# A change to a kernel

A Trainium2 kernel in Tile. Each change is traced through the code before it is run; then its result is given, and at the end why.

## The inputs

From the reference program:

~~~python
D_MODEL = 2048
BATCH = 1
SEQ = 256
DEPTH = 1
D_MIX = D_MODEL
D_RG = D_MIX // 2
D_S5 = D_MIX - D_RG
RG_HEADS = 16
RG_HEAD_DIM = D_RG // RG_HEADS
RG_CONV_W = 4
RG_C = 8.0
S5_GROUP = 16
S5_GROUPS = D_S5 // S5_GROUP
S5_STATE = 64
DT_MIN = 1e-3
DT_MAX = 1e-1
D_FF = 3 * D_MODEL
FFN_CONV_W = 3
EPS = 1e-6
D_IN = 2 * D_RG + D_S5
kernel_name = "hymba_style_rglru_s5_convffn_block"
_first_inputs = setup_inputs
_narrow_inputs = setup_inputs
~~~

The reference program's inputs, by name, type and shape:

~~~text
x: float32 [1, 256, 2048]
norm1_g: float32 [1, 2048]
w_in: float32 [1, 2048, 3072]
rg_conv_w: float32 [1, 4, 1024]
rg_conv_b: float32 [1, 1024]
rg_wa: float32 [1, 16, 64, 64]
rg_ba: float32 [1, 1024]
rg_wi: float32 [1, 16, 64, 64]
rg_bi: float32 [1, 1024]
rg_lambda: float32 [1, 1024]
s5_log_dt: float32 [1, 64]
s5_a_re: float32 [1, 64, 64]
s5_a_im: float32 [1, 64, 64]
s5_b_re: float32 [1, 64, 64, 16]
s5_b_im: float32 [1, 64, 64, 16]
s5_c_re: float32 [1, 64, 16, 64]
s5_c_im: float32 [1, 64, 16, 64]
s5_d: float32 [1, 1024]
s5_w_glu: float32 [1, 1024, 1024]
s5_b_glu: float32 [1, 1024]
out_norm_rg_g: float32 [1, 1024]
out_norm_s5_g: float32 [1, 1024]
w_out: float32 [1, 2048, 2048]
norm2_g: float32 [1, 2048]
ffn_w_up: float32 [1, 2048, 12288]
ffn_conv_w: float32 [1, 3, 12288]
ffn_conv_b: float32 [1, 12288]
ffn_w_down: float32 [1, 6144, 2048]
final_norm_g: float32 [2048]
~~~

## The kernel

This version passes the check below.

~~~python
import math
from contextlib import ExitStack
import concourse.bass as bass
import concourse.tile as tile
from concourse import mybir
from concourse._compat import with_exitstack
F32 = mybir.dt.float32
F32R = mybir.dt.float32r
I32 = mybir.dt.int32
AF = mybir.ActivationFunctionType
ALU = mybir.AluOpType
P = 128
D = 2048
T = 256
DH = 1024
FF = 6144
EPS = 1e-6
KX = D // P
KH = DH // P
KF = FF // P
NST = 32
BL = 4
NB = T // BL
NX, NY = 8, 8
KC = 8
ORDER = """
U0 U1 U2 P0 U3 P1 U4 P2 U5 P3 B0 X0 T0 U6 P4 T1 U7 P5 T2
S0 P6 S1 P7 B1 K0 S2 N0 T3 S3 K1 S4 Y0 N1 T4 S5 K2 S6 Y1 N2 T5 S7 K3
G0 Y2 N3 T6 G1 K4 G2 Y3 N4 T7 G3 K5 G4 F0 Y4 N5 G5 F1 K6 G6 F2 Y5 N6 G7 F3 K7
W0 W1 R0 E0 Y6 N7 E1 Z0 W2 E2 Z1 W3 E3 Y7 Z2 W4 E4 Z3 W5 E5 F4 Z4 W6 E6 F5 Z5 W7 E7 F6 Z6
W8 E8 W9 E9 W10 E10 W11 E11 W12 E12 W13 E13 W14 E14 W15 E15 F7 Z7
L0 L1 L2 L3 L4 L5 L6 L7 Q0 V0 V1 V2 V3 V4 V5 V6 V7 V8 V9 V10 V11 V12 V13 V14 V15
"""
HEAD = (0, 1, 16, 2)
XV = (1, 3)
HEAD_LOADS = "a0 b0 c0 d0 x1 w1 p w2 x2 w3 x3 w4 w5 w6 w7"
MAGIC = 12582912.0
LOG2E = 1.4426950408889634
LN2_HI = 0.693359375
LN2_LO = -2.12194440054690583e-4
PI = math.pi
def _top(v, bits):
    e = math.floor(math.log2(abs(v))) + 1
    q = 2.0 ** (bits - e)
    return math.trunc(v * q) / q
PI_A = _top(PI, 11)
PI_B = _top(PI - PI_A, 11)
PI_C = PI - PI_A - PI_B
_COLS = [
    ("g1", KX), ("g2", KX), ("gf", KX),
    ("rcw", 4 * KH), ("rcb", KH), ("rba", KH), ("rbi", KH),
    ("s5d", KH), ("bglu", KH), ("grg", KH), ("gs5", KH),
    ("fcw", 3 * 2 * KF), ("fcb", 2 * KF),
    ("logdt", NST), ("lam", KH), ("are", NST), ("aim", NST),
    ("step", NX + NY), ("ident", P),
]
COL = {}
_n = 0
for _name, _w in _COLS:
    COL[_name] = (_n, _w)
    _n += _w
NCOL = _n
@with_exitstack
def block_kernel(ctx, tc, a, out):
    nc = tc.nc
    V, S, G, PE = nc.vector, nc.scalar, nc.gpsimd, nc.tensor
    cpool = ctx.enter_context(tc.tile_pool(name="cpool", bufs=1))
    wpool = ctx.enter_context(tc.tile_pool(name="wpool", bufs=3))
    work = ctx.enter_context(tc.tile_pool(name="work", bufs=2))
    psm = ctx.enter_context(tc.tile_pool(name="psm", bufs=4, space=bass.MemoryType.PSUM))
    ps1 = ctx.enter_context(tc.tile_pool(name="ps1", bufs=1, space=bass.MemoryType.PSUM))
    par = cpool.tile([P, NCOL], F32, name="par")
    S.dma_start(par[:, :KX], a["par"][:, :KX])
    def col(name, i=0, n=1):
        o = COL[name][0] + i
        return par[:, o:o + n]
    ident = col("ident", 0, P)
    ones = cpool.tile([P, P], F32, name="ones")
    G.memset(ones, 1.0)
    eps_t = cpool.tile([P, 1], F32, name="eps_t")
    G.memset(eps_t, EPS)
    hpi_t = cpool.tile([P, 1], F32, name="hpi_t")
    G.memset(hpi_t, PI / 2)
    ADD = V
    WIDE = "FDAWVL"
    WB = 2
    PB = 2
    TB = 3
    WARM = 12
    CUT, CUT_END = 4, 3
    PRI = 400
    U2E = nc.sync
    def keep(tag, shape=(P, T), dt=F32):
        return cpool.tile(list(shape), dt, tag=tag, name=tag)
    last_fn = []
    def fn(out, src, func, **kw):
        ins = S.activation(out, src, func, **kw).ins
        if last_fn:
            tc.add_manual_dep(ins, last_fn[0].name, mybir.DependencyInfo(
                mybir.DependencyClass.NoSync, mybir.DependencyReason.DATA), reason="table order")
        last_fn[:] = [ins]
    due = []
    def later(n, fn):
        due.append([n, fn])
    def flush(all_=False):
        for d in list(due):
            d[0] -= 1
            if d[0] <= 0 or all_:
                due.remove(d)
                d[1]()
    def load(src, ot, kc):
        raw = wpool.tile([P, KC, P], F32, tag="raw", name="raw", bufs=4)
        nc.sync.dma_start(raw, src[ot, kc])
        return raw
    def w_parts():
        wh = wpool.tile([P, KC, P], F32R, tag="wh", name="wh")
        wl = wpool.tile([P, KC, P], F32R, tag="wl", name="wl")
        return wh, wl
    pieces = [1]
    def part(raw, wh, wl, k=slice(0, KC)):
        S.copy(wh[:, k, :], raw[:, k, :])
        n = (k.stop - k.start) // pieces[0]
        for i in range(k.start, k.stop, n):
            V.tensor_tensor(wl[:, i:i + n, :], raw[:, i:i + n, :], wh[:, i:i + n, :].bitcast(F32), ALU.subtract)
    def step(ps, wide, wh, wl, kk, x, first, last):
        if wide:
            PE.matmul(ps, lhsT=wh[:, kk, :], rhs=x, start=first, stop=False)
        else:
            PE.matmul(ps[:, 0, :], lhsT=wh[:, kk, :], rhs=x[:, 0, :], start=first, stop=False)
            PE.matmul(ps[:, 0, :], lhsT=wh[:, kk, :], rhs=x[:, 1, :], start=False, stop=False)
        PE.matmul(ps[:, 0, :], lhsT=wl[:, kk, :], rhs=x[:, 0, :], start=False, stop=last)
    def total(ps, wide):
        if not wide:
            return ps[:, 0, :]
        t = work.tile([P, T], F32, tag="t", name="t")
        S.copy(t, ps[:, 1, :])
        V.tensor_tensor(t, t, ps[:, 0, :], ALU.add)
        return t
    def product(src, ot, kcs, xs, wide=False):
        ps = psm.tile([P, 2, T], F32, tag="main", name="ps")
        n = len(kcs) * KC
        j = 0
        for kc in kcs:
            raw = load(src, ot, kc)
            wh, wl = w_parts()
            part(raw, wh, wl)
            for kk in range(KC):
                step(ps, wide, wh, wl, kk, xs[j], j == 0, j == n - 1)
                j += 1
        flush()
        return ps
    def split(pool, tag, src, gcol, e=None, **kw):
        x = pool.tile([P, 2, T], F32R, tag=tag, name="sp", **kw)
        h, l = x[:, 0, :], x[:, 1, :]
        if gcol is None:
            S.copy(h, src)
            V.tensor_tensor(l, src, h.bitcast(F32), ALU.subtract)
        else:
            if e is V:
                V.tensor_scalar(h, src, gcol, None, ALU.mult)
            else:
                S.activation(h, src, AF.Copy, scale=gcol)
            V.scalar_tensor_tensor(l, src, gcol, h.bitcast(F32), ALU.mult, ALU.subtract)
        return x
    def rstd(parts_, dim, tag):
        ss = ps1.tile([P, 2], F32, tag="tp", name="ss")
        for h in range(2):
            for i, acc in enumerate(parts_):
                PE.matmul(ss[:, h:h + 1], lhsT=acc[:, P * h:P * h + P], rhs=ones[:, 0:1],
                          start=(i == 0), stop=(i == len(parts_) - 1))
        s = work.tile([P, 2], F32, tag="rs", name="rs")
        fn(s, ss, AF.Sqrt, bias=eps_t, scale=1.0 / dim)
        V.reciprocal(s, s)
        b = ps1.tile([P, T], F32, tag="tp", name="rb")
        for h in range(2):
            PE.matmul(b[:, P * h:P * h + P], lhsT=s[:, h:h + 1].to_broadcast([P, P]), rhs=ident, start=True, stop=True)
        r = keep(tag)
        S.copy(r, b)
        return b, r
    def rstd_direct(acc, dim, tag):
        ss = ps1.tile([P, T], F32, tag="tp", name="ss")
        PE.matmul(ss, lhsT=ones, rhs=acc, start=True, stop=True)
        r = keep(tag)
        fn(r, ss, AF.Sqrt, bias=eps_t, scale=1.0 / dim)
        V.reciprocal(r, r)
        return r
    def add_sq(acc, src, first):
        if first:
            S.activation(acc, src, AF.Square)
        else:
            q = work.tile([P, T], F32, tag="sq", name="sq", bufs=3)
            S.activation(q, src, AF.Square)
            G.tensor_tensor(acc, acc, q, ALU.add)
    fn(work.tile([P, 1], F32, tag="rs", name="sqrt_set"), eps_t, AF.Sqrt)
    wz = ps1.tile([P, P], F32, tag="y", name="wz")
    for _ in range(WARM):
        PE.matmul(wz, lhsT=ones, rhs=ones, start=True, stop=True)
    xq, xs = [], []
    raw0 = {}
    for name in HEAD_LOADS.split():
        if name == "p":
            nc.sync.dma_start(par[:, KX:], a["par"][:, KX:])
            continue
        i, (o, n) = int(name[1:]), {"x": (0, 4), "w": (0, 8), "a": (0, 2), "b": (2, 2), "c": (0, 4), "d": (4, 4)}[name[0]]
        if name[0] in "xab":
            if o == 0:
                xq.append(keep(f"xq{i}", (P, 4, T)))
            nc.sync.dma_start(xq[i][:, o:o + n, :], a["xT"][:, 4 * i + o:4 * i + o + n, :])
        else:
            if o == 0:
                raw0[i] = wpool.tile([P, KC, P], F32, tag="raw", name="raw", bufs=4)
            nc.sync.dma_start(raw0[i][:, o:o + n, :], a["w_in"][HEAD[i % len(HEAD)], i // len(HEAD), :, o:o + n, :])
    def x_split(k):
        xs.append(split(cpool, f"x{k}", xq[k // 4][:, k % 4, :], col("g1", k), V if k in XV else S))
    with ExitStack() as ph:
        mix = ph.enter_context(tc.tile_pool(name="mix", bufs=1))
        mw = ph.enter_context(tc.tile_pool(name="mw", bufs=2))
        early = {c: psm.tile([P, 2, T], F32, tag="main", name="ps") for c in HEAD}
        acc1 = mix.tile([P, 4, T], F32, tag="e4", name="acc1")
        for i in range(2 * len(HEAD)):
            kc, ci = divmod(i, len(HEAD))
            ps = early[HEAD[ci]]
            wh, wl = w_parts()
            n = KC // 2 if ci == 0 else KC
            for r in range(0, KC, n):
                ks = range(KC * kc + r, KC * kc + r + n)
                if ci == 0:
                    x_split(ks[0])
                part(raw0[i], wh, wl, slice(r, r + n))
                if ci == 0:
                    for k in ks[1:]:
                        x_split(k)
                    t = ks[0] // 4
                    q = mix.tile([P, 4, T], F32, tag=("tau", "q4")[t % 2], name="q") if t else acc1
                    S.activation(q, xq[t], AF.Square)
                    if t:
                        (V if t == 3 else G).tensor_tensor(acc1, acc1, q, ALU.add)
                for k in ks:
                    step(ps, "A" in WIDE, wh, wl, k % KC, xs[k], k == 0, k == KX - 1)
        with tc.high_priority(offset=PRI):
            for n in (2, 1):
                V.tensor_tensor(acc1[:, :n, :], acc1[:, :n, :], acc1[:, n:2 * n, :], ALU.add)
            rstd1 = rstd_direct(acc1[:, 0, :], D, "rstd1")
        pieces[0] = CUT
        ahead = tc.high_priority(offset=PRI)
        ahead.__enter__()
        room = [mw.tile([P, 2 * T], F32, tag=t, name="room", bufs=WB) for t in ("wa", "wb", "wx", "wa", "wb", "wx")]
        places = {}
        def tl(n, nm, dt=F32):
            if nm in ("r4", "m4sp", "m8sp"):
                return mix.tile([P, n], dt, name=nm)
            if nm not in places:
                i = len(places)
                places[nm] = room[i // 12][:, 40 * (i % 12):40 * (i % 12) + 40]
            t = places[nm][:, :n]
            return t if dt == F32 else t.bitcast(dt)
        def stt(e, out, x, c, y, op0, op1):
            if e is V:
                V.scalar_tensor_tensor(out, x, c, y, op0, op1)
            else:
                t = tl(NST + KH, "between")[:, :out.shape[1]]
                G.tensor_scalar(t, x, c, None, op0)
                G.tensor_tensor(out, t, y, op1)
        def exp_parts(e, x, n, tag):
            def part_(nm, dt=F32):
                return tl(NST + KH, tag + nm, dt)[:, :n]
            xc, kf, f, p = (part_(nm) for nm in ("x", "k", "f", "p"))
            k1, k2 = (part_(nm) for nm in ("k1", "k2"))
            i1, i2 = (part_(nm, I32) for nm in ("i1", "i2"))
            f2, f4, pa, pb_, pc_ = (part_(nm) for nm in ("f2", "f4", "a", "b", "c"))
            e.tensor_scalar(xc, x, 120.0, -180.0, ALU.min, ALU.max)
            e.tensor_scalar(kf, xc, LOG2E, MAGIC, ALU.mult, ALU.add)
            e.tensor_scalar(kf, kf, MAGIC, None, ALU.subtract)
            stt(e, f, kf, -LN2_HI, xc, ALU.mult, ALU.add)
            stt(e, f, kf, -LN2_LO, f, ALU.mult, ALU.add)
            e.tensor_tensor(f2, f, f, ALU.mult)
            e.tensor_scalar(p, f, 1.0 / 5040, 1.0 / 720, ALU.mult, ALU.add)
            e.tensor_scalar(pa, f, 1.0 / 120, 1.0 / 24, ALU.mult, ALU.add)
            e.tensor_scalar(pb_, f, 1.0 / 6, 0.5, ALU.mult, ALU.add)
            stt(e, pc_, f2, 1.0 / 40320, p, ALU.mult, ALU.add)
            e.tensor_tensor(f4, f2, f2, ALU.mult)
            e.tensor_tensor(pa, pa, f2, ALU.mult)
            e.tensor_tensor(p, pc_, f4, ALU.mult)
            e.tensor_tensor(pa, pa, pb_, ALU.add)
            e.tensor_tensor(p, p, pa, ALU.add)
            e.tensor_tensor(p, p, f2, ALU.mult)
            e.tensor_tensor(p, p, f, ALU.add)
            e.tensor_scalar(k1, kf, 0.5, MAGIC, ALU.mult, ALU.add)
            e.tensor_scalar(k1, k1, MAGIC, None, ALU.subtract)
            e.tensor_tensor(k2, kf, k1, ALU.subtract)
            for kk, ii in ((k1, i1), (k2, i2)):
                e.tensor_scalar(kk, kk, -127.0, 127.0, ALU.max, ALU.add)
                e.tensor_scalar(ii, kk, 8388608.0, None, ALU.mult)
            return p, i1.bitcast(F32), i2.bitcast(F32)
        nE = NST + KH
        lamc = col("lam", 0, KH)
        e_in = tl(nE, "e_in")
        V.tensor_copy(e_in[:, 0:NST], col("logdt", 0, NST))
        V.tensor_scalar(e_in[:, NST:nE], lamc, -1.0, None, ALU.mult)
        V.tensor_tensor(e_in[:, NST:nE], e_in[:, NST:nE], lamc, ALU.min)
        p0, s0, s1 = exp_parts(G, e_in, nE, "d")
        ex = tl(nE, "ex")
        stt(G, ex, p0, 1.0, s0, ALU.add, ALU.mult)
        G.tensor_tensor(ex, ex, s1, ALU.mult)
        dt = ex[:, 0:NST]
        wexp = ex[:, NST:nE]
        are, aim = col("are", 0, NST), col("aim", 0, NST)
        xre, th = tl(NST, "xre"), tl(NST, "th")
        G.tensor_tensor(xre, are, dt, ALU.mult)
        G.tensor_tensor(th, aim, dt, ALU.mult)
        kt = tl(NST, "kt")
        G.tensor_scalar(kt, th, 1.0 / (2 * PI), MAGIC, ALU.mult, ALU.add)
        G.tensor_scalar(kt, kt, MAGIC, 2.0, ALU.subtract, ALU.mult)
        for c in (PI_A, PI_B, PI_C):
            stt(G, th, kt, -c, th, ALU.mult, ALU.add)
        G.tensor_scalar(th, th, 3.1415925, -3.1415925, ALU.min, ALU.max)
        sn, sh = tl(NST, "sn"), tl(NST, "sh")
        fn(sn, th, AF.Sin)
        fn(sh, th, AF.Sin, scale=0.5)
        hi, lo, turn, thq = tl(NST, "hi"), tl(NST, "lo"), tl(NST, "turn"), tl(NST, "thq")
        G.tensor_copy(thq.rearrange("p (c g h) -> p c g h", g=2, h=2), th.rearrange("p (c h g) -> p c g h", g=2, h=2))
        G.tensor_scalar(turn, thq, BL / (2 * PI), None, ALU.mult)
        G.tensor_scalar(hi, thq, BL / (2 * PI), 6144.0, ALU.mult, ALU.add)
        G.tensor_scalar(hi, hi, 6144.0, None, ALU.subtract)
        stt(G, lo, hi, -PI_A * 2 / BL, thq, ALU.mult, ALU.add)
        stt(G, lo, hi, -PI_B * 2 / BL, lo, ALU.mult, ALU.add)
        stt(G, lo, hi, -PI_C * 2 / BL, lo, ALU.mult, ALU.add)
        G.tensor_scalar(lo, lo, BL / (2 * PI), None, ALU.mult)
        xc, xs_ = (mix.tile([P, NST, NX + NY], F32, name=t) for t in ("xc", "xs"))
        q, n = xs_, xc
        steps = col("step", 0, NX + NY).unsqueeze(1).to_broadcast([P, NST, NX + NY])
        def wide(v):
            return v.unsqueeze(2).to_broadcast([P, NST, NX + NY])
        V.tensor_tensor(n, wide(turn), steps, ALU.mult)
        V.tensor_scalar(n, n, MAGIC, None, ALU.add)
        V.tensor_scalar(n, n, MAGIC, None, ALU.subtract)
        V.tensor_tensor(q, wide(hi), steps, ALU.mult)
        V.tensor_tensor(q, q, n, ALU.subtract)
        V.tensor_tensor(n, wide(lo), steps, ALU.mult)
        V.tensor_tensor(q, q, n, ALU.add)
        V.tensor_scalar(q, q, 0.5, -0.5, ALU.min, ALU.max)
        S.activation(n, q, AF.Abs)
        def sines():
            fn(xs_, q, AF.Sin, scale=6.283185)
            fn(xc, n, AF.Sin, scale=-6.283185, bias=hpi_t)
        pr, r0, r1 = exp_parts(V, xre, NST, "r")
        rad, em1, sc = tl(NST, "rad"), tl(NST, "em1"), tl(NST, "sc")
        V.scalar_tensor_tensor(rad, pr, 1.0, r0, ALU.add, ALU.mult)
        V.tensor_tensor(rad, rad, r1, ALU.mult)
        V.tensor_tensor(em1, pr, r0, ALU.mult)
        V.tensor_tensor(em1, em1, r1, ALU.mult)
        V.tensor_tensor(sc, r0, r1, ALU.mult)
        V.scalar_tensor_tensor(em1, sc, -1.0, em1, ALU.add, ALU.add)
        r4, rr = tl(NST, "r4"), tl(NST, "rr")
        V.tensor_tensor(rr, rad, rad, ALU.mult)
        rr = rr.rearrange("p (c h g) -> p c g h", g=2, h=2)
        V.tensor_tensor(r4.rearrange("p (c g h) -> p c g h", g=2, h=2), rr, rr, ALU.mult)
        cm1, cs = tl(NST, "cm1"), tl(NST, "cs")
        V.scalar_tensor_tensor(cm1, sh, -2.0, sh, ALU.mult, ALU.mult)
        V.tensor_scalar(cs, cm1, 1.0, None, ALU.add)
        are_, aim_ = (mix.tile([P, BL - 1, NST], F32, name=t) for t in ("ar", "ai"))
        (ar3, ar2, abr), (ai3, ai2, mim) = ([t[:, e, :] for e in range(BL - 1)] for t in (are_, aim_))
        mre, t1, t2 = tl(NST, "mre"), tl(NST, "t1"), tl(NST, "t2")
        V.tensor_tensor(mre, em1, cs, ALU.mult)
        V.tensor_tensor(mre, mre, cm1, ALU.add)
        V.tensor_tensor(mim, rad, sn, ALU.mult)
        V.tensor_tensor(abr, rad, cs, ALU.mult)
        den = tl(NST, "den")
        V.tensor_tensor(den, are, are, ALU.mult)
        V.tensor_tensor(t1, aim, aim, ALU.mult)
        V.tensor_tensor(den, den, t1, ALU.add)
        V.reciprocal(den, den)
        def times(ore, oim, xre_, xim_, yre, yim, t):
            V.tensor_tensor(ore, xre_, yre, ALU.mult)
            V.tensor_tensor(t[0], xim_, yim, ALU.mult)
            V.tensor_tensor(oim, xre_, yim, ALU.mult)
            V.tensor_tensor(t[1], xim_, yre, ALU.mult)
            V.tensor_tensor(ore, ore, t[0], ALU.subtract)
            V.tensor_tensor(oim, oim, t[1], ALU.add)
        times(ar2, ai2, abr, mim, abr, mim, (t1, t2))
        times(ar3, ai3, ar2, ai2, abr, mim, (t1, t2))
        fr, fi, nfr, ft = (mix.tile([P, BL, NST], F32, name=t) for t in ("fr", "fi", "nfr", "ft"))
        fre, fim = fr[:, BL - 1, :], fi[:, BL - 1, :]
        V.tensor_tensor(fre, mre, are, ALU.mult)
        V.tensor_tensor(t1, mim, aim, ALU.mult)
        V.tensor_tensor(fre, fre, t1, ALU.add)
        V.tensor_tensor(fre, fre, den, ALU.mult)
        V.tensor_tensor(fim, mim, are, ALU.mult)
        V.tensor_tensor(t2, mre, aim, ALU.mult)
        V.tensor_tensor(fim, fim, t2, ALU.subtract)
        V.tensor_tensor(fim, fim, den, ALU.mult)
        times(fr[:, :BL - 1, :], fi[:, :BL - 1, :], are_, aim_,
              *(v.unsqueeze(1).to_broadcast([P, BL - 1, NST]) for v in (fre, fim)),
              (nfr[:, :BL - 1, :], ft[:, :BL - 1, :]))
        V.tensor_scalar(nfr, fr, -1.0, None, ALU.mult)
        ahead.__exit__(None, None, None)
        pads = []
        for i in range(PB):
            shapes = ("bp", [P, 2, 4, 32]), ("cp", [P, BL, 2, 4, 32]), ("cb", [P, BL - 1, P]), ("dec", [P, 4, NB])
            pads.append([mix.tile(sh, F32, name=f"{t}{i}") for t, sh in shapes])
            for t in pads[i]:
                G.memset(t, 0.0)
        def s5_tables(c):
            sn_t = mw.tile([P, 4, NB], F32, tag="sn_t", name="sn_t", bufs=TB)
            cs_t = mw.tile([P, 4, NB], F32, tag="cs_t", name="cs_t", bufs=TB)
            t4 = slice(4 * c, 4 * c + 4)
            xc_, xs4 = (v[:, t4, :NX].unsqueeze(3).to_broadcast([P, 4, NX, NY]) for v in (xc, xs_))
            yc_, ys4 = (v[:, t4, NX:].unsqueeze(2).to_broadcast([P, 4, NX, NY]) for v in (xc, xs_))
            for o, f, g, op in ((cs_t, xc_, xs4, ALU.subtract), (sn_t, xs4, xc_, ALU.add)):
                m = mw.tile([P, 4, NB], F32, tag="tm", name="tm", bufs=1)
                G.tensor_tensor(o.rearrange("p s (a b) -> p s a b", a=NX), f, yc_, ALU.mult)
                G.tensor_tensor(m.rearrange("p s (a b) -> p s a b", a=NX), g, ys4, ALU.mult)
                G.tensor_tensor(o, o, m, op)
            return cs_t, sn_t
        def s5_mats(c):
            pk = mw.tile([P, 2, 2, 4, 16], F32, tag="pk", name="pk")
            bp, cp, cbs, dec = pads[c % PB]
            nc.sync.dma_start(pk, a["s5p"][c, :, :256])
            nc.sync.dma_start(cp[:, BL - 1], a["s5p"][c, :, 256:])
            bre, bim, cre, cim = (pk[:, k // 2, k % 2] for k in range(4))
            st4 = slice(4 * c, 4 * c + 4)
            S.copy(dec[:, :, 1:], r4[:, st4].unsqueeze(2).to_broadcast([P, 4, NB - 1]))
            ball = mw.tile([P, 2, 4, 16, BL], F32, tag="ball", name="ball", bufs=1)
            sh = [P, 4, BL, 16]
            fr4, fi4, nf4 = (f[:, :, st4].rearrange("p k i -> p i k").unsqueeze(3).to_broadcast(sh) for f in (fr, fi, nfr))
            br4, bi4 = (b.unsqueeze(2).to_broadcast(sh) for b in (bre, bim))
            for m, (f1, x1, x2_) in enumerate(((fr4, br4, bi4), (nf4, bi4, br4))):
                m1, m2 = (mw.tile(sh, F32, tag=t, name=t, bufs=1) for t in ("m1", "m2"))
                G.tensor_tensor(m1, x1, f1, ALU.mult)
                G.tensor_tensor(m2, x2_, fi4, ALU.mult)
                G.tensor_tensor(ball[:, m].rearrange("p i c k -> p i k c"), m1, m2, ALU.subtract)
            sh = [P, BL - 1, 4, 16]
            ar4, ai4 = (v[:, :, st4].unsqueeze(3).to_broadcast(sh) for v in (are_, aim_))
            cr4, ci4 = (v.unsqueeze(1).to_broadcast(sh) for v in (cre, cim))
            for m, (x1, x2_, op) in enumerate(((cr4, ci4, ALU.subtract), (ci4, cr4, ALU.add))):
                m1, m2 = (mw.tile(sh, F32, tag=t, name=t, bufs=1) for t in ("m1", "m2"))
                G.tensor_tensor(m1, x1, ar4, ALU.mult)
                G.tensor_tensor(m2, x2_, ai4, ALU.mult)
                for h in range(2):
                    rp = slice(64 * h, 64 * h + 64)
                    G.tensor_tensor(cp[rp, :BL - 1, m, :, 16 * h:16 * h + 16], m1[rp], m2[rp], op)
            for h in range(2):
                rp = slice(64 * h, 64 * h + 64)
                S.copy(bp[rp, :, :, 16 * h:16 * h + 16], ball[rp, :, :, :, BL - 1])
            tp = ps1.tile([P, 2, 2, P], F32, tag="tp", name="tp")
            for m in range(2):
                for h in range(2):
                    PE.transpose(tp[:, m, h, :], ball[:, m, 2 * h:2 * h + 2].rearrange("p g c k -> p (g c k)"), ident)
            bt = mw.tile([P, 2, 2, P], F32, tag="bt", name="bt")
            S.copy(bt, tp)
            cb = ps1.tile([P, BL - 1, 32], F32, tag="tp", name="cb")
            for m in range(2):
                for i in range(4):
                    PE.matmul(cb[32 * i:32 * i + 32], lhsT=bp[:, m, i, :], rhs=cp[:, 1:, m, i, :],
                              start=m == 0, stop=m == 1)
            for i in range(4):
                rp = slice(32 * i, 32 * i + 32)
                S.copy(cbs[rp, :, rp], cb[rp])
            u4 = mw.tile([P, 2, 2, NB], F32, tag="u4", name="u4")
            for i in range(4):
                for m in range(2):
                    r, g = 32 * i + 16 * m, 64 * (i % 2)
                    U2E.dma_start(u4[g:g + 64, i // 2, m, :], us[c][r:r + 16])
            return bt, u4, dec, cbs, cp
        def s5_scan(c, cs_t, sn_t, bt, u4, dec):
            bk = ps1.tile([P, 2, 2 * T], F32, tag="bu", name="bu")
            for m in range(2):
                for h in range(2):
                    o = NB * (2 * m + h)
                    for g in range(2):
                        for hd in range(2):
                            rows, cols = slice(64 * g, 64 * g + 64), slice(64 * hd, 64 * hd + 64)
                            PE.matmul(bk[cols, g, o:o + NB], lhsT=bt[rows, m, h, cols], rhs=u4[rows, h, hd, :],
                                      start=True, stop=True)
            wa, wb, wx = (mw.tile([P, 2, 4, NB], F32, tag=t, name=t, bufs=WB) for t in ("wa", "wb", "wx"))
            v = bk[:, :, :T].rearrange("p g (m x) -> p g m x", m=2)
            for w, t in ((wa, cs_t), (wb, sn_t)):
                V.tensor_tensor(w.rearrange("p m (g h) t -> p g m (h t)", g=2), v,
                                t.rearrange("p (g h) t -> p g (h t)", g=2).unsqueeze(2).to_broadcast([P, 2, 2, 2 * NB]),
                                ALU.mult)
            V.tensor_tensor(wa[:, 0], wa[:, 0], wb[:, 1], ALU.subtract)
            V.tensor_tensor(wa[:, 1], wa[:, 1], wb[:, 0], ALU.add)
            for m in range(2):
                w = wa[:, m].rearrange("p s t -> p (s t)")
                V.tensor_tensor_scan(w, dec.rearrange("p s t -> p (s t)"), w, 0.0, ALU.mult, ALU.add)
            for w, t in ((wx, cs_t), (wb, sn_t)):
                V.tensor_tensor(w.rearrange("p m s t -> p m (s t)"), wa.rearrange("p m s t -> p m (s t)"),
                                t.rearrange("p s t -> p (s t)").unsqueeze(1).to_broadcast([P, 2, 4 * NB]), ALU.mult)
            V.tensor_tensor(wx[:, 0], wx[:, 0], wb[:, 1], ALU.add)
            V.tensor_tensor(wx[:, 1], wx[:, 1], wb[:, 0], ALU.subtract)
            return wx
        def s5_out(c, x, cbs, cp):
            uc = us[c]
            y = ps1.tile([P, BL, NB], F32, tag="y", name="y")
            tiles = [(i, slice(32 * i, 32 * i + 32), 2 * (i % 2) + i // 2) for i in range(4)]
            for m in range(2):
                for i, rows, s in tiles:
                    PE.matmul(y[rows, BL - 1, :], lhsT=cp[:, BL - 1, m, i, :], rhs=x[:, m, s, :],
                              start=m == 0, stop=m == 1)
            for d in range(BL - 1):
                PE.matmul(y[:, d:BL - 1, :], lhsT=cbs[:, BL - 2 - d, :], rhs=uc[:, :BL - 1 - d, :],
                          start=d == 0, stop=False)
            for j in range(BL - 1):
                for m in range(2):
                    for i, rows, s in tiles:
                        PE.matmul(y[rows, j, 1:], lhsT=cp[:, BL - 2 - j, m, i, :], rhs=x[:, m, s, :NB - 1],
                                  start=False, stop=j == BL - 2 and m == 1)
            V.scalar_tensor_tensor(uc, uc, col("s5d", c), y, ALU.mult, ALU.add)
        sps, sp2, spp = tl(KH, "sps"), tl(KH, "sp2"), tl(KH, "spp")
        V.tensor_scalar(sp2, wexp, 2.0, None, ALU.add)
        V.reciprocal(sp2, sp2)
        V.tensor_tensor(sps, wexp, sp2, ALU.mult)
        V.tensor_tensor(sp2, sps, sps, ALU.mult)
        V.tensor_scalar(spp, sp2, 1.0 / 17, None, ALU.mult)
        for m in (15, 13, 11, 9, 7, 5, 3):
            V.scalar_tensor_tensor(spp, spp, 1.0 / m, sp2, ALU.add, ALU.mult)
        V.scalar_tensor_tensor(spp, spp, 1.0, sps, ALU.add, ALU.mult)
        m4sp = tl(KH, "m4sp")
        V.tensor_scalar(m4sp, lamc, -1.0, 0.0, ALU.mult, ALU.max)
        V.scalar_tensor_tensor(m4sp, spp, 2.0, m4sp, ALU.mult, ALU.add)
        V.tensor_scalar(m4sp, m4sp, -4.0, None, ALU.mult)
        m8sp = tl(KH, "m8sp")
        V.tensor_scalar(m8sp, m4sp, 2.0, None, ALU.mult)
        us, tabs, mats, outs = {}, {}, {}, {}
        taus, convs, gates = {}, {}, {}
        yr, zs, ys, tops, x2 = {}, {}, {}, {}, {}
        xr, xq2 = [], []
        rs = {}
        aa = [keep(f"xq{2 + i}", (P, 4, T)) for i in range(2)]
        bu = [keep(f"xq{i}", (P, 4, T)) for i in range(2)]
        acc_rg, acc_s5 = (mix.tile([P, T], F32, tag="acc", name=n, bufs=2) for n in ("acc_rg", "acc_s5"))
        acc2 = keep("accx")
        def w_in_col(o):
            wide = "A" in WIDE
            return total(early[o] if o in early else product(a["w_in"], o, (0, 1), xs, wide), wide)
        def rg_u(j):
            if j == CUT_END:
                pieces[0] = 1
            ps = w_in_col(j)
            u = work.tile([P, T], F32, tag="u", name="u")
            V.tensor_tensor(u, ps, rstd1, ALU.mult)
            cv = mw.tile([P, T], F32, tag="rcv", name="rcv", bufs=3)
            S.activation(cv, u, AF.Identity, bias=col("rcb", j), scale=col("rcw", 3 * KH + j))
            for d in (1, 2, 3):
                V.scalar_tensor_tensor(cv[:, d:], u[:, :T - d], col("rcw", (3 - d) * KH + j), cv[:, d:],
                                       ALU.mult, ALU.add)
            rw = mw.tile([P, 2, P], F32, tag="rw", name="rw")
            nc.sync.dma_start(rw, a["rgw"][j])
            convs[j] = cv, rw
        def rg_gates(j):
            cv, rw = convs[j]
            if j % 4 == 0:
                taus[j // 4] = mix.tile([P, 4, T], F32, tag="tau", name="tau")
            tau = taus[j // 4]
            pg = ps1.tile([P, 2, T], F32, tag="y", name="pg")
            for m in range(2):
                PE.matmul(pg[:, m, :], lhsT=rw[:, m, :], rhs=cv, start=True, stop=True)
            fn(tau[:, j % 4, :], pg[:, 0, :], AF.Sigmoid, bias=col("rba", j))
            ig = mw.tile([P, T], F32, tag="ig", name="ig")
            fn(ig, pg[:, 1, :], AF.Sigmoid, bias=col("rbi", j))
            G.tensor_tensor(bu[j // 4][:, j % 4, :], ig, cv, ALU.mult)
        def rg_batch(g):
            b4, a4, tau = bu[g], aa[g], taus[g]
            e4, q4 = (mix.tile([P, 4, T], F32, tag=t, name=t) for t in ("e4", "q4"))
            for i in range(4):
                j = 4 * g + i
                fn(e4[:, i, :], tau[:, i, :], AF.Exp, scale=m8sp[:, j:j + 1])
                fn(tau[:, i, :], tau[:, i, :], AF.Tanh, scale=m4sp[:, j:j + 1])
            V.tensor_scalar(q4, e4, 0.5, 0.5, ALU.mult, ALU.add)
            V.tensor_scalar(e4, tau, -1.0, 1.0, ALU.mult, ALU.add)
            fn(tau, tau, AF.Sqrt, scale=-4.0)
            V.tensor_tensor(e4, e4, q4, ALU.mult)
            V.scalar_tensor_tensor(q4, e4, -2.0, q4, ALU.add, ALU.mult)
            V.tensor_scalar(a4, q4, -2.0, -1.0, ALU.mult, ALU.add)
            G.tensor_tensor(b4, b4, q4, ALU.mult)
            G.tensor_tensor(b4, b4, tau, ALU.mult)
        def rg_out(j):
            bj = bu[j // 4][:, j % 4, :]
            ps = w_in_col(8 + j)
            V.tensor_tensor_scan(bj, aa[j // 4][:, j % 4, :], bj, 0.0, ALU.mult, ALU.add)
            u = work.tile([P, T], F32, tag="u", name="u")
            V.tensor_tensor(u, ps, rstd1, ALU.mult)
            ge = work.tile([P, T], F32, tag="cv", name="ge")
            fn(ge, u, AF.Gelu_apprx_tanh)
            yv = work.tile([P, T], F32, tag="rg", name="yv")
            V.scalar_tensor_tensor(yv, ge, -1.0, bj, ALU.mult, ALU.mult)
            add_sq(acc_rg, yv, j == 0)
            yr[j] = split(mix, f"y{j}", yv, col("grg", j))
        def s5_u(c):
            ps = w_in_col(16 + c)
            us[c] = mix.tile([P, BL, NB], F32, name=f"us{c}")
            V.tensor_tensor(us[c].rearrange("p b t -> p t b"), ps.rearrange("p (t b) -> p t b", b=BL),
                            rstd1.rearrange("p (t b) -> p t b", b=BL), ALU.mult)
        def s5_gelu(c):
            z = us[c].rearrange("p b t -> p (b t)")
            fn(z, z, AF.Gelu_apprx_tanh)
        def s5_split(c):
            zs[c] = split(cpool, f"x{c}", us[c].rearrange("p b t -> p (b t)"), None)
        def rg_top(o):
            tops[o] = product(a["w_out"], o, (0,), yr, "W" in WIDE)
        def rg_add(o):
            if not xr:
                for i in range(4):
                    t = keep(f"xq{i}", (P, 4, T))
                    nc.sync.dma_start(t, a["xT"][:, 4 * i:4 * i + 4, :])
                    xr.extend(t[:, k, :] for k in range(4))
                    xq2.append(t)
            u = work.tile([P, T], F32, tag="u", name="u")
            V.tensor_tensor(u, total(tops[o], "W" in WIDE), rs["rg"], ALU.mult)
            G.tensor_tensor(xr[o], xr[o], u, ALU.add)
        def s5_glu(j):
            ps = total(product(a["w_glu"], j, (0,), zs, "L" in WIDE), "L" in WIDE)
            sg = work.tile([P, T], F32, tag="cv", name="sg")
            fn(sg, ps, AF.Sigmoid, bias=col("bglu", j))
            ov = work.tile([P, T], F32, tag="rg", name="ov")
            V.tensor_tensor(ov.rearrange("p (t b) -> p b t", b=BL), us[j],
                            sg.rearrange("p (b t) -> p b t", b=BL), ALU.mult)
            add_sq(acc_s5, ov, j == 0)
            tag, n = (("wa", WB), ("wb", WB), ("wx", WB), ("bt", WB))[j % 4]
            ys[j] = split(mw, tag, ov, col("gs5", j), bufs=n)
        def s5_top(o):
            ps = total(product(a["w_out"], o, (1,), ys, "V" in WIDE), "V" in WIDE)
            u = work.tile([P, T], F32, tag="u", name="u")
            V.tensor_tensor(u, ps, rs["s5"], ALU.mult)
            V.tensor_tensor(xr[o], xr[o], u, ALU.add)
            add_sq(acc2, xr[o], o == 0)
            x2[o] = split(cpool, f"x{o}", xr[o], col("g2", o))
        steps = {
            "U": rg_u, "P": rg_gates, "B": rg_batch, "G": rg_out,
            "S": s5_u, "F": s5_gelu, "Z": s5_split, "L": s5_glu, "X": lambda _: sines(),
            "T": lambda c: tabs.update({c: s5_tables(c)}),
            "K": lambda c: mats.update({c: s5_mats(c)}),
            "N": lambda c: outs.update({c: s5_scan(c, *tabs[c], *mats[c][:3])}),
            "Y": lambda c: s5_out(c, outs[c], *mats[c][3:]),
            "W": rg_top, "E": rg_add, "V": s5_top,
            "R": lambda _: rs.update(rg=rstd([acc_rg], DH, "rstd_rg")[1]),
            "Q": lambda _: rs.update(s5=rstd([acc_s5], DH, "rstd_s5")[1]),
        }
        for name in ORDER.split():
            steps[name[0]](int(name[1:]))
        later(1, lambda: rs.update(n2=rstd([acc2], D, "rstd1")[1]))
    with ExitStack() as ph:
        hp = ph.enter_context(tc.tile_pool(name="hp", bufs=1))
        hs = []
        def up(o):
            ps = total(product(a["w_up"], o, (0, 1), x2, "F" in WIDE), "F" in WIDE)
            u = work.tile([P, T], F32, tag="u", name="u")
            V.tensor_tensor(u, ps, rs["n2"], ALU.mult)
            cv = work.tile([P, T], F32, tag="cv", name="cv")
            S.activation(cv, u, AF.Identity, bias=col("fcb", o), scale=col("fcw", 2 * 2 * KF + o))
            for d in (1, 2):
                V.scalar_tensor_tensor(cv[:, d:], u[:, :T - d], col("fcw", (2 - d) * 2 * KF + o), cv[:, d:],
                                       ALU.mult, ALU.add)
            return cv
        for j in range(KF):
            cg = up(j)
            ge = work.tile([P, T], F32, tag="rg", name="ge")
            fn(ge, cg, AF.Gelu_apprx_tanh)
            cv = up(KF + j)
            hv = hp.tile([P, T], F32, tag="hv", name="hv", bufs=2)
            V.tensor_tensor(hv, ge, cv, ALU.mult)
            hs.append(split(hp, f"h{j}", hv, None))
        accf = keep("accx")
        for o in range(KX):
            wide = "D" in WIDE and o < KX - 1
            ps = product(a["w_down"], o, range(KF // KC), hs, wide)
            for h in range(1 + wide):
                V.tensor_tensor(xr[o], xr[o], ps[:, h, :], ALU.add)
            if o < KX - 1:
                add_sq(accf, xr[o], o == 0)
            else:
                last_sq = work.tile([P, T], F32, tag="sq", name="last_sq", bufs=3)
                S.activation(last_sq, xr[o], AF.Square)
            S.activation(xr[o], xr[o], AF.Copy, scale=col("gf", o))
            if o == KX - 2:
                fn(work.tile([P, 1], F32, tag="rs", name="sqrt_set"), accf[:, 0:1], AF.Sqrt)
        rf_ps, rf = rstd([accf, last_sq], D, "rstd1")
        for o in range(KX):
            if o % 3 == 2:
                G.tensor_tensor(xr[o], xr[o], rf, ALU.mult)
            else:
                V.tensor_tensor(xr[o], xr[o], rf_ps, ALU.mult)
            if o % 2:
                i = o // 4
                k = slice(o % 4 - 1, o % 4 + 1)
                nc.sync.dma_start(out[:, o - 1:o + 1, :], xq2[i][:, k, :])
def _tiles(w, np):
    k, m = w.shape
    return np.ascontiguousarray(w.reshape(k // (P * KC), KC, P, m // P, P).transpose(3, 0, 2, 1, 4))
def _vec(v, np):
    return v.reshape(-1, P).T
def arrange(np, x, norm1_g, w_in, rg_conv_w, rg_conv_b, rg_wa, rg_ba, rg_wi, rg_bi, rg_lambda,
            s5_log_dt, s5_a_re, s5_a_im, s5_b_re, s5_b_im, s5_c_re, s5_c_im, s5_d, s5_w_glu, s5_b_glu,
            out_norm_rg_g, out_norm_s5_g, w_out, norm2_g, ffn_w_up, ffn_conv_w, ffn_conv_b, ffn_w_down,
            final_norm_g):
    f = np.float32
    par = np.zeros((P, NCOL), f)
    def put(name, v):
        o, n = COL[name]
        par[:, o:o + n] = v
    put("g1", _vec(norm1_g[0], np))
    put("g2", _vec(norm2_g[0], np))
    put("gf", _vec(final_norm_g, np))
    put("rcw", _vec(rg_conv_w[0].reshape(-1), np))
    put("rcb", _vec(rg_conv_b[0], np))
    put("rba", _vec(rg_ba[0], np))
    put("rbi", _vec(rg_bi[0], np))
    put("lam", _vec(rg_lambda[0], np))
    put("s5d", _vec(s5_d[0], np))
    put("bglu", _vec(s5_b_glu[0], np))
    put("grg", _vec(out_norm_rg_g[0], np))
    put("gs5", _vec(out_norm_s5_g[0], np))
    put("fcw", _vec(ffn_conv_w[0].reshape(-1), np))
    put("fcb", _vec(ffn_conv_b[0], np))
    put("logdt", np.repeat(s5_log_dt[0], 64).reshape(NST, P).T)
    put("are", s5_a_re[0].reshape(NST, P).T)
    put("aim", s5_a_im[0].reshape(NST, P).T)
    put("step", np.concatenate([np.arange(0, NB, NY, dtype=f), np.arange(NY, dtype=f)]))
    put("ident", np.eye(P, dtype=f))
    def states(b):
        return b.reshape(NST, P, 16).transpose(1, 0, 2)
    def padded(b):
        o = np.zeros((P, NST, 32), f)
        o[:64, :, :16] = b[:64]
        o[64:, :, 16:] = b[64:]
        return o
    def diag(w):
        o = np.zeros((KH, P, P), f)
        for h in range(16):
            r = 64 * (h % 2)
            o[h // 2, r:r + 64, r:r + 64] = w[h]
        return o
    b2 = [states(b[0]) for b in (s5_b_re, s5_b_im)]
    c2 = [states(np.swapaxes(c[0], 1, 2)) for c in (s5_c_re, s5_c_im)]
    s5 = [v.reshape(P, KH, -1) for v in (*b2, *c2, padded(c2[0]), padded(c2[1]))]
    s5 = np.concatenate(s5, 2).transpose(1, 0, 2)
    return {
        "xT": np.ascontiguousarray(x[0].T.reshape(KX, P, T).transpose(1, 0, 2)),
        "par": par,
        "s5p": np.ascontiguousarray(s5),
        "rgw": np.ascontiguousarray(np.stack([diag(rg_wa[0]), diag(rg_wi[0])], 2)),
        "w_in": _tiles(w_in[0], np), "w_glu": _tiles(s5_w_glu[0], np), "w_out": _tiles(w_out[0], np),
        "w_up": _tiles(ffn_w_up[0], np), "w_down": _tiles(ffn_w_down[0], np),
    }
def kernel(**inputs):
    import numpy as np
    import concourse.bacc as bacc
    from concourse.bass_utils import run_bass_kernel_spmd
    arrays = arrange(np, **{k: np.asarray(v) for k, v in inputs.items()})
    nc = bacc.Bacc("TRN2", target_bir_lowering=False, num_devices=1)
    aps = {
        k: nc.dram_tensor(f"in_{k}", v.shape, mybir.dt.from_np(v.dtype), kind="ExternalInput").ap()
        for k, v in arrays.items()
    }
    out = nc.dram_tensor("out_y", (P, KX, T), F32, kind="ExternalOutput").ap()
    with tile.TileContext(nc, schedule_with_timeline_sim=True) as tc:
        block_kernel(tc, aps, out)
    r = run_bass_kernel_spmd(nc, [{f"in_{k}": v for k, v in arrays.items()}], core_ids=[0])
    y = r.results[0]["out_y"]
    return np.ascontiguousarray(y.transpose(1, 0, 2).reshape(D, T).T)[None]
~~~

## The check

Each version is built for the chip and then run in the instruction-level simulator with its race detector on. The run must end, and the outputs must be finite and agree with the reference within bounds. A version can fail by a data race, a semaphore race, a deadlock, NaN or inf, wrong values, a read of memory that it has not written, or a refusal by the build. The simulator fills memory that was never written with NaN and refuses most reads of bytes that still belong to an earlier tile. Tile gives a tile its slot at its first write; tiles of one tag take their slots in the order in which the code first writes them, while other ready work may be reordered; a deadlock over slots is found when the kernel is built.

## Change 1, to the kernel above

~~~diff
--- before.py
+++ after.py
@@ -174,9 +174,11 @@
         b = ps1.tile([P, T], F32, tag="tp", name="rb")
         for h in range(2):
             PE.matmul(b[:, P * h:P * h + P], lhsT=s[:, h:h + 1].to_broadcast([P, P]), rhs=ident, start=True, stop=True)
+        if tag is None:
+            return b
         r = keep(tag)
         S.copy(r, b)
-        return b, r
+        return r
     def rstd_direct(acc, dim, tag):
         ss = ps1.tile([P, T], F32, tag="tp", name="ss")
         PE.matmul(ss, lhsT=ones, rhs=acc, start=True, stop=True)
@@ -633,12 +635,12 @@
             "N": lambda c: outs.update({c: s5_scan(c, *tabs[c], *mats[c][:3])}),
             "Y": lambda c: s5_out(c, outs[c], *mats[c][3:]),
             "W": rg_top, "E": rg_add, "V": s5_top,
-            "R": lambda _: rs.update(rg=rstd([acc_rg], DH, "rstd_rg")[1]),
-            "Q": lambda _: rs.update(s5=rstd([acc_s5], DH, "rstd_s5")[1]),
+            "R": lambda _: rs.update(rg=rstd([acc_rg], DH, "rstd_rg")),
+            "Q": lambda _: rs.update(s5=rstd([acc_s5], DH, "rstd_s5")),
         }
         for name in ORDER.split():
             steps[name[0]](int(name[1:]))
-        later(1, lambda: rs.update(n2=rstd([acc2], D, "rstd1")[1]))
+        later(1, lambda: rs.update(n2=rstd([acc2], D, "rstd1")))
     with ExitStack() as ph:
         hp = ph.enter_context(tc.tile_pool(name="hp", bufs=1))
         hs = []
@@ -674,16 +676,14 @@
             S.activation(xr[o], xr[o], AF.Copy, scale=col("gf", o))
             if o == KX - 2:
                 fn(work.tile([P, 1], F32, tag="rs", name="sqrt_set"), accf[:, 0:1], AF.Sqrt)
-        rf_ps, rf = rstd([accf, last_sq], D, "rstd1")
+        rf = rstd([accf, last_sq], D, None)
         for o in range(KX):
-            if o % 3 == 2:
-                G.tensor_tensor(xr[o], xr[o], rf, ALU.mult)
-            else:
-                V.tensor_tensor(xr[o], xr[o], rf_ps, ALU.mult)
-            if o % 2:
-                i = o // 4
-                k = slice(o % 4 - 1, o % 4 + 1)
-                nc.sync.dma_start(out[:, o - 1:o + 1, :], xq2[i][:, k, :])
+            V.tensor_tensor(xr[o], xr[o], rf, ALU.mult)
+            i, k = divmod(o, 4)
+            if o in (0, 1, KX - 2, KX - 1):
+                nc.sync.dma_start(out[:, o:o + 1, :], xq2[i][:, k:k + 1, :])
+            elif k % 2:
+                nc.sync.dma_start(out[:, o - 1:o + 1, :], xq2[i][:, k - 1:k + 1, :])
 def _tiles(w, np):
     k, m = w.shape
     return np.ascontiguousarray(w.reshape(k // (P * KC), KC, P, m // P, P).transpose(3, 0, 2, 1, 4))
~~~

### Trace

**Step 1. The hunks.**
- Hunk 1, `rstd`: with `tag is None` it returns the PSUM tile `b` (pool `ps1`, tag "tp", bufs=1) and skips `keep(tag)` and `S.copy(r, b)`. Otherwise it returns the SBUF tile `r` alone.
- Hunk 2: the callers "R", "Q" and `later(1, ...)` drop the `[1]`.
- Hunk 3a: the final call becomes `rstd([accf, last_sq], D, None)`, so `rf` names the PSUM tile.
- Hunk 3b: all 16 scalings run as `V.tensor_tensor(xr[o], xr[o], rf, ALU.mult)`; the GpSimd branch goes.
- Hunk 3c: the stores from `xq2[i]` to `out` get new conditions and slices.

**Step 2. Return values.** Does any caller still expect a pair? `rstd` has four callers.
- "R" passes "rstd_rg", "Q" passes "rstd_s5" and the `later` lambda passes "rstd1". Each now gets `r`, the object that `[1]` picked out of `(b, r)` before.
- `rs["rg"]`, `rs["s5"]` and `rs["n2"]` are therefore still SBUF tiles of shape [128, 256], written by `S.copy(r, b)`.
- The fourth call assigns one name, `rf`, and receives one tile.
- `rstd_direct` is a separate function and always returned `r`.

No unpacking is left that mismatches.

**Step 3. Who writes the bytes of `rf`?** With `tag=None` the function runs up to the loop over `b = ps1.tile([P, T], F32, tag="tp", name="rb")`.
- h=0 writes columns 0:128 and h=1 writes columns 128:256, each with `start=True, stop=True`.
- `lhsT=s[:, h:h + 1].to_broadcast([P, P])` has 128 columns, so all 128 partitions are written.
- 256 fp32 values are 1024 bytes per partition, within one 2 KiB bank.

Does the second `start=True` spoil the first half? The Trainium skill, "PSUM — Partial Sum Buffer", states that a first matmul clears the written-bits of the bank and not the data, and that untouched bytes stay readable by VectorE. Nothing accumulates onto columns 0:128 afterwards, so both halves hold rstd per token at the first read. `tag` is used nowhere else in the function, so `keep(None)` is never reached.

**Step 4. Legality of the new multiply.** In `V.tensor_tensor(xr[o], xr[o], rf, ALU.mult)`, `xr[o]` is `t[:, k, :]` of a `keep(f"xq{i}", (P, 4, T))` tile: SBUF, [128, 256], fp32. `rf` is PSUM, [128, 256], fp32.
- The same PSUM page allows VectorE one tensor input from PSUM, and this instruction has exactly one.
- The output goes to SBUF, so no PSUM write rule applies.
- Only one input is in SBUF, and it starts at partition 0.

Could GpSimd still receive `rf`, now a PSUM tile? The line `G.tensor_tensor(xr[o], xr[o], rf, ALU.mult)` is deleted along with its `if o % 3 == 2`, so o = 2, 5, 8, 11, 14 go to VectorE like the rest.

**Step 5. The removed `S.copy(r, b)` and its waits.** In the last call this copy read the bank of `b` on ScalarE and wrote a new "rstd1" tile.
- Its waits were on the two matmuls and on the release of the earlier "rstd1" tile (`rs["n2"]`).
- Its only readers were the GpSimd multiplies, which are also removed.
- After the matmuls, the bank of `b` is now touched by VectorE alone, so no pair of engines shares it.
- VectorE's wait for TensorE follows from its own read of `b`, which Tile tracks as a read after write.

Nothing that remains depended on the copy for its ordering.

**Step 6. The slot of tag "tp".** The tag has one slot. In the last call `ss` takes it first, and `fn(s, ss, AF.Sqrt, ...)` is its last reader. `b` takes it at the matmul with h=0, which needs `s` after `V.reciprocal(s, s)`, so `ss` is finished by then. Can a later tile wait for the slot while the 16 multiplies hold it? No `ps1.tile` call follows in the code, so `b` stays valid to the end and no cycle forms. The SBUF "rstd1" slot simply gets one user fewer, and no allocation grows.

**Step 7. Neighbours on VectorE.** Before the loop stands `V.reciprocal(s, s)` on a `work` tile. The 16 multiplies touch disjoint slices `xr[0]` to `xr[15]`. Each reads `xr[o]` after `S.activation(xr[o], xr[o], AF.Copy, scale=col("gf", o))`, a dependency on the same tile bytes that Tile orders. Each `xr[o]` is scaled exactly once, by `rf`, which holds the values the SBUF copy held.

**Step 8. The stores, trip by trip.** `i, k = divmod(o, 4)`, and `xr[o]` is `xq2[o // 4][:, o % 4, :]`, since `xr.extend(t[:, k, :] for k in range(4))` is consumed at once for each `t`. KX = 16, so the single stores are at o = 0, 1, 14, 15.

| o | i, k | branch | out columns | source |
|---|---|---|---|---|
| 0 | 0, 0 | single | 0:1 | xq2[0][:, 0:1] |
| 1 | 0, 1 | single | 1:2 | xq2[0][:, 1:2] |
| 2 | 0, 2 | none | | |
| 3 | 0, 3 | pair | 2:4 | xq2[0][:, 2:4] |
| 5 | 1, 1 | pair | 4:6 | xq2[1][:, 0:2] |
| 7 | 1, 3 | pair | 6:8 | xq2[1][:, 2:4] |
| 9 | 2, 1 | pair | 8:10 | xq2[2][:, 0:2] |
| 11 | 2, 3 | pair | 10:12 | xq2[2][:, 2:4] |
| 13 | 3, 1 | pair | 12:14 | xq2[3][:, 0:2] |
| 14 | 3, 2 | single | 14:15 | xq2[3][:, 2:3] |
| 15 | 3, 3 | single | 15:16 | xq2[3][:, 3:4] |

Trips 4, 6, 8, 10 and 12 have even k and store nothing. Is a column stored twice? At o=1 and o=15, k is odd, but the `if` matches first and the `elif` is skipped, so columns 0 and 14 are not written again. The count is 4 singles plus 6 pairs, 4 + 12 = 16 columns, each once. The largest index is 16 in `out` of shape (128, 16, 256) and 4 in `xq2[i]`, both in bounds.

**Step 9. Order of stores against multiplies.** Does a store leave before its column is scaled? Each store follows, in the code, the multiplies of the columns it reads: o for a single, o-1 and o for a pair. The new case is a single store in flight beside the next multiply in the same tile: at o=0 the DMA reads `xq2[0][:, 0:1]`, bytes 0 to 1023 of the row, while trip 1 writes bytes 1024 to 2047. At o=14 the ranges are 2048 to 3071 and 3072 to 4095. They are disjoint. The ten DMAs also write disjoint parts of `out`, so their completion order is irrelevant.

**Step 10. Legality of the single stores.** Both sides are [128, 1, 256] fp32, with no cast and no transpose, issued from `nc.sync`. The source is SBUF, not PSUM. Each partition moves one contiguous run of 1024 bytes, and dim 0 carries the partitions.

**Step 11. Weighing.** No fault was found. The riskiest new access is the use of the PSUM tile under the name `rf` by all 16 trips. It is closed by `V.tensor_tensor(xr[o], xr[o], rf, ALU.mult)` being its only reader, and by the two matmuls that fill all 256 columns. The second risk, coverage of `out`, is closed by the table in step 8. The version is expected to build, run to the end and match the reference.

Verdict before the run: it passes the check (chance of passing: 96 in 100).

### Result

The version passed the check.

## Why change 1 passed

A near version produced NaN or inf:

~~~text
output 0 (1, 256, 2048): relative error nan (under 2e-2 is asked for); farthest at (0, 0, 1792): nan for 4.62190580368042; 32768 of 524288 elements are not finite
~~~

From that version to this one:

~~~diff
--- before.py
+++ after.py
@@ -681,5 +681,5 @@
             V.tensor_tensor(xr[o], xr[o], rf, ALU.mult)
             i, k = divmod(o, 4)
-            if o in (0, 1, KX - 1):
+            if o in (0, 1, KX - 2, KX - 1):
                 nc.sync.dma_start(out[:, o:o + 1, :], xq2[i][:, k:k + 1, :])
             elif k % 2:
~~~

The place that could most easily break is the coverage of `out` by the new stores. The rule comes from the code: each of the 16 column blocks needs exactly one `dma_start`, and the `elif k % 2` pair store is skipped whenever the `if` matches.

At o=15, `divmod(15, 4)` gives k=3. The single store takes that trip, so the pair 14:16, which `if o % 2` stored in the kernel before the change, is no longer issued. Block 14 has k=2, so the `elif` does not fire on its own trip either. Only `KX - 2` in `if o in (0, 1, KX - 2, KX - 1)` stores it. With that entry there are 4 single stores and 6 pair stores, 4 + 12 = 16 blocks.

The near version has `(0, 1, KX - 1)` and never writes `out[:, 14, :]`. The simulator fills unwritten memory with NaN. The message matches: one block is 128 × 256 = 32768 elements, the count it gives as not finite, and 1792 = 14 × 128 is the first feature of block 14.

The PSUM tile `rf` is legal because VectorE alone reads it, as its one PSUM input; the Trainium skill, "PSUM — Partial Sum Buffer", allows that. Neither version was run on a chip.

The trace in hindsight. Step 8 decided it: its table gives every trip's store, including the single at o=14 that the near version lacks, and the count of 4 singles and 6 pairs over 16 blocks holds on recount. Step 11 ranked coverage of `out` second, behind the PSUM read, while the near version's failure lies in coverage. Steps 5, 7 and 9 rested on Tile's dependency tracking, whose lines are not printed; the pass with the race detector on settles that ordering for the simulator only.

To carry over. When a change splits the final stores into an `if` for single blocks and an `elif` for pairs, list the output blocks written on every trip. A single store on a trip that would have stored a pair leaves the pair's other block needing its own store.
